# A change to a kernel

A Trainium2 kernel in Tile. Each change is traced through the code before it is run; then its result is given, and at the end why.

## The inputs

From the reference program:

~~~python
D_MODEL = 1024
BATCH = 1
SEQ = 256
DEPTH = 2
GRID_W = 64
MEM_LEN = 256
HEAD_DIM = 64
Q_BLOCK = 128
ROPE_THETA = 10000.0
LN_EPS = 1e-5
RMS_EPS = 1e-6
NA_HEADS = 4
NA_ROWS = 8
NA_COLS = 16
GQA_HEADS = 8
GQA_KV_HEADS = 2
GQA_GROUP = GQA_HEADS // GQA_KV_HEADS
MLA_HEADS = 4
MLA_Q_RANK = 256
MLA_KV_RANK = 128
MLA_NOPE = 64
MLA_ROPE = 32
MLA_V = 64
N_BRANCH = 3
A_WIDTH = NA_HEADS * HEAD_DIM
B_WIDTH = GQA_HEADS * HEAD_DIM
C_WIDTH = MLA_HEADS * MLA_V
IN_SPLITS = (A_WIDTH, A_WIDTH, A_WIDTH,
             B_WIDTH, GQA_KV_HEADS * HEAD_DIM, GQA_KV_HEADS * HEAD_DIM,
             MLA_Q_RANK, MLA_KV_RANK, MLA_ROPE,
             N_BRANCH * D_MODEL)
IN_COLS = sum(IN_SPLITS)
MEM_HEADS = 4
MEM_HEAD_DIM = D_MODEL // MEM_HEADS
D_FF = ((8 * D_MODEL // 3 + 127) // 128) * 128
N_EXPERTS = 8
TOP_K = 2
N_DENSE = (DEPTH + 1) // 2
N_MOE = DEPTH // 2
ALPHA = (2 * DEPTH) ** 0.25
BETA = (8 * DEPTH) ** -0.25
kernel_name = 'hybrid_natten_gqa_mla_moe_encoder'
~~~

The reference program's inputs, by name, type and shape:

~~~text
x: float32 [1, 256, 1024]
mem: float32 [1, 256, 1024]
emb_ln_g: float32 [1024]
emb_ln_b: float32 [1024]
w_in: float32 [2, 1024, 5024]
na_rpb: float32 [2, 4, 15, 31]
gqa_q_norm: float32 [2, 64]
gqa_k_norm: float32 [2, 64]
mla_q_norm: float32 [2, 256]
mla_kv_norm: float32 [2, 128]
mla_w_uq: float32 [2, 256, 384]
mla_w_ukv: float32 [2, 128, 512]
w_proj_a: float32 [2, 256, 1024]
w_proj_b: float32 [2, 512, 1024]
w_proj_c: float32 [2, 256, 1024]
w_out: float32 [2, 1024, 1024]
mem_wq: float32 [2, 1024, 1024]
mem_wkv: float32 [2, 1024, 2048]
mem_wo: float32 [2, 1024, 1024]
ln_g: float32 [2, 3, 1024]
ln_b: float32 [2, 3, 1024]
ffn_w_gu: float32 [1, 1024, 5632]
ffn_w_down: float32 [1, 2816, 1024]
moe_router: float32 [1, 1024, 8]
moe_w_gu: float32 [1, 8, 1024, 5632]
moe_w_down: float32 [1, 8, 2816, 1024]
~~~

## The kernel

This version passes the check below. Parts that the changes do not touch are left out, as marked.

~~~python
from contextlib import ExitStack
import numpy as np
import concourse.bass as bass
import concourse.tile as tile
from concourse import mybir
FT = mybir.dt.float32
FR = mybir.dt.float32r
BF = mybir.dt.bfloat16
I32 = mybir.dt.int32
U32 = mybir.dt.uint32
AF = mybir.ActivationFunctionType
OP = mybir.AluOpType
AX = mybir.AxisListType
PSUM = bass.MemoryType.PSUM
DEPTH, S, D, M = 2, 256, 1024, 256
GRID_W = 64
NA_ROWS, NA_COLS = 8, 16
DFF, E = 2816, 8
ALPHA = float((2 * DEPTH) ** 0.25)
LN_EPS, RMS_EPS = 1e-5, 1e-6
NEG = -1.0e30
CAP = 128
class Pack:
    def __init__(self, name, K, chunks, groups):
        self.name, self.K, self.chunks, self.groups = name, K, chunks, groups
        self.off, o = {}, 0
        for c, (c0, cn) in enumerate(chunks):
            for g, (k0, kn) in enumerate(groups):
                self.off[c, g] = o
                o += 128 * kn * cn
        self.size = o
    def host(self, w, out):
        w3 = w.reshape(self.K // 128, 128, w.shape[1])
        for c, (c0, cn) in enumerate(self.chunks):
            for g, (k0, kn) in enumerate(self.groups):
                o = self.off[c, g]
                out[o:o + 128 * kn * cn].reshape(128, kn, cn)[:] = \
                    w3[k0:k0 + kn, :, c0:c0 + cn].transpose(1, 0, 2)
def cut(a, b, n):
    return [(i, min(n, b - i)) for i in range(a, b, n)]
ALL = [(0, 8)]
P_IN = Pack("w_in", D, [(1536, 256), (1792, 160)] + cut(512, 1536, 256) + cut(0, 512, 256)
            + cut(1952, 5024, 256), ALL)
P_PROJ = Pack("w_proj", D, cut(0, 1024, 256), ALL)
P_OUT = Pack("w_out", D, cut(0, 1024, 256), ALL)
P_Q = Pack("mem_wq", D, cut(0, 1024, 256), ALL)
P_KV = Pack("mem_wkv", D, cut(0, 2048, 256), ALL)
P_O = Pack("mem_wo", D, cut(0, 1024, 256), ALL)
P_FU = Pack("ffn_gu", D, [x for j in range(0, DFF, 256) for x in ((j, 256), (DFF + j, 256))], ALL)
GUC = [x for j in range(6) for x in ((j * 512, min(512, DFF - j * 512)),
                                     (DFF + j * 512, min(512, DFF - j * 512)))]
P_GU = Pack("gu", D, GUC, cut(0, 8, 4))
P_DN = Pack("dn", DFF, cut(0, 1024, 512), cut(0, 22, 4))
MIX = [P_IN, P_PROJ, P_OUT, P_Q, P_KV, P_O]
def _rope(seq, rot):
    t = np.arange(seq)
    row = (t // GRID_W).astype(np.float32)
    col = (t % GRID_W).astype(np.float32)
    n = rot // 4
    inv = (10000.0 ** (-np.arange(n, dtype=np.float32) / np.float32(n))).astype(np.float32)
    ang = np.concatenate([row[:, None] * inv, col[:, None] * inv], axis=-1).astype(np.float32)
    c, s = np.cos(ang), np.sin(ang)
    cc = np.concatenate([c, c], 1).astype(np.float32)
    ss = np.concatenate([-s, s], 1).astype(np.float32)
    return np.ascontiguousarray(np.stack([cc, ss], 1).reshape(2, 128, 2, rot).transpose(1, 0, 2, 3))
def _bias(rpb):
    t = np.arange(S)
    r, c = t // GRID_W, t % GRID_W
    c0 = np.clip(c - NA_COLS // 2, 0, GRID_W - NA_COLS)
    inside = (c[None, :] >= c0[:, None]) & (c[None, :] < c0[:, None] + NA_COLS)
    dr = r[None, :] - r[:, None] + NA_ROWS - 1
    dc = np.clip(c[None, :] - c[:, None] + NA_COLS - 1, 0, 2 * NA_COLS - 2)
    out = np.full((DEPTH, 4, S, S), NEG, np.float32)
    out[:, :, inside] = rpb[:, :, dr[inside], dc[inside]]
    return np.ascontiguousarray(out.reshape(DEPTH, 4, 2, 128, S).transpose(0, 1, 3, 2, 4))
# ... lines 76 to 86 left out
        src = {"w_in": a["w_in"][l], "w_out": a["w_out"][l], "mem_wq": a["mem_wq"][l],
               "mem_wkv": a["mem_wkv"][l], "mem_wo": a["mem_wo"][l],
               "w_proj": np.concatenate([a["w_proj_a"][l], a["w_proj_c"][l], a["w_proj_b"][l]], 0)}
# ... lines 90 to 115 left out
def bcast(ap, off, n):
    return bass.AP(tensor=ap.tensor, offset=ap.offset + off, ap=[[0, 128], [1, n]])
def f32(ap):
    return ap.bitcast(FT)
class K:
    def __init__(self, ctx, tc, I, out):
        self.tc, self.nc, self.I, self.out = tc, tc.nc, I, out
        nc = self.nc
        P = lambda **kw: ctx.enter_context(tc.tile_pool(**kw))
        self.const = P(name="const", bufs=1)
        self.wp = P(name="wp", bufs=3)
        self.tp = P(name="tp", bufs=2)
        self.xp = P(name="xp", bufs=2)
        self.sm = P(name="sm", bufs=4)
        self.mm = P(name="mm", bufs=3, space=PSUM)
        self.ps = P(name="ps", bufs=2, space=PSUM)
        c = self.const
        self.idn = c.tile([128, 128], FT, name="idn")
        nc.sync.dma_start(self.idn, I["eye"])
        self.half = c.tile([128, 1], FT, name="half")
        nc.vector.memset(self.half, -0.5)
        self.raws, self.nraw = [self.wp], 0
        self.cuts = 4
        self.base = {}
        o = 0
# ... lines 141 to 144 left out
    def unit(self, src, base, pk, c, g):
        nc = self.nc
        cn, kn = pk.chunks[c][1], pk.groups[g][1]
        o = base + pk.off[c, g]
        n = kn * cn
        raw = self.raws[self.nraw % len(self.raws)].tile([128, n], FT, name="raw", tag="raw")
        self.nraw += 1
        nc.sync.dma_start(raw, bass.AP(tensor=src.tensor, offset=src.offset + o, ap=[[n, 128], [1, n]]))
        hi = self.wp.tile([128, kn, cn], FR, name="hi", tag="hi")
        lo = self.wp.tile([128, kn, cn], FR, name="lo", tag="lo")
# ... lines 155 to 161 left out
        return hi, lo
    def chunk(self, src, base, pk, c):
        return [(k0, kn, *self.unit(src, base, pk, c, g)) for g, (k0, kn) in enumerate(pk.groups)]
    def mix(self, pk, l, c):
        return self.chunk(self.I["wm"], self.base[pk.name, l], pk, c)
    def mm3(self, out, a, b, first, last, **kw):
        t = self.nc.tensor
        t.matmul(out, a[0], b[0], start=first, stop=False, **kw)
        t.matmul(out, a[0], b[1], start=False, stop=False, **kw)
        t.matmul(out, a[1], b[0], start=False, stop=last, **kw)
    def tm(self, ps, xT, units, t0, c0=0, cn=None, tn=128, K0=0, KT=8):
        for k0, kn, hi, lo in units:
            for k in range(kn):
                kk = k0 + k
                a = [x[:, kk, t0:t0 + tn] for x in xT]
                cols = slice(c0, hi.shape[2] if cn is None else c0 + cn)
                self.mm3(ps, a, (hi[:, k, cols], lo[:, k, cols]), kk == K0, kk == K0 + KT - 1)
    def fm(self, ps, xT, units, b, ks=range(8)):
        for k0, kn, hi, lo in units:
            for k in range(kn):
                kk = k0 + k
                if kk not in ks:
                    continue
                w = (hi[:, k, b * 128:(b + 1) * 128], lo[:, k, b * 128:(b + 1) * 128])
                self.mm3(ps, w, [x[:, kk, :] for x in xT], kk == ks[0], kk == ks[-1])
    def split(self, src, hi, lo, scale=None):
        nc = self.nc
        if scale is None:
            nc.scalar.activation(hi, src, AF.Copy)
            nc.vector.tensor_tensor(lo, src, f32(hi), op=OP.subtract)
        else:
            nc.scalar.activation(hi, src, AF.Copy, scale=scale)
            nc.vector.scalar_tensor_tensor(lo, src, scale, f32(hi), op0=OP.mult, op1=OP.subtract)
    def T8(self, name):
        return [self.tp.tile([128, 8, S], FR, name=name + s, tag="T" + s) for s in "hl"]
    def load_ln(self, i):
        gb = self.xp.tile([128, 2, D], FT, name="gb", tag="gb", bufs=1)
        self.nc.sync.dma_start(gb.rearrange("p a d -> p (a d)"), bcast(self.I["lnv"], i * 2 * D, 2 * D))
        return gb
    def rsqrt(self, out, v, n):
        self.nc.gpsimd.tensor_tensor(out, v, self.half.to_broadcast([128, n]), op=OP.pow)
    def stats(self, y, t, i):
        if t == i == 0:
            self.st = [self.sm.tile([128, 2, 6], FT, name="st") for _ in range(2)]
        self.nc.vector.bn_stats(self.st[t][:, i], y[:, t, i * 512:(i + 1) * 512])
    def ln(self, y, t, gb, out, then=None):
        nc = self.nc
        ag = self.sm.tile([128, 2], FT, name="ag")
        nc.vector.bn_aggr(ag, self.st[t])
        rs = self.sm.tile([128, 2], FT, name="rs")
# ... lines 212 to 221 left out
    def ln_all(self, y, i):
        nc = self.nc
        gb = self.load_ln(i)
        xT = self.T8("xT")
        for t in range(2):
            def transpose(j):
                p = self.ps.tile([128, 4, 128], FT, name="pt", tag="t")
                for b in range(4):
                    c = (4 * j + b) * 128
                    nc.tensor.transpose(p[:, b, :], y[:, t, c:c + 128], self.idn)
                self.split(p, *(z[:, 4 * j:4 * j + 4, t * 128:(t + 1) * 128] for z in xT))
            self.ln(y, t, gb, y, transpose)
        return xT
    def residual(self, units_of, xT, x):
        for i in range(2):
            u = [units_of(2 * i + c) for c in range(2)]
            for t in range(2):
                p = self.mm.tile([128, 2, 256], FT, name="pm", tag="mm")
                for c in range(2):
                    self.tm(p[:, c], xT, u[c], t * 128)
                self.add(x, t, i, p)
    def add(self, x, t, i, p):
        a = x[:, t, i * 512:i * 512 + 512]
        self.nc.vector.scalar_tensor_tensor(a, a, ALPHA, p, op0=OP.mult, op1=OP.add)
        self.stats(x, t, i)
    def fm_unit(self, xT, u):
        p = self.mm.tile([128, 2, S], FT, name="pm", tag="mm")
        for b in range(2):
            self.fm(p[:, b], xT, u, b)
        return p
    def tm_unit(self, xT, u):
        p = self.mm.tile([128, 2, u[0][2].shape[2]], FT, name="pm", tag="mm")
        for t in range(2):
            self.tm(p[:, t], xT, u, t * 128)
        return p
    def head(self, *a):
        self.head_out(*a[:1], self.head_p(*a[:3], *a[4:6]), a[3], a[6])
    def head_p(self, pool, q, k, scale, bias):
        nc = self.nc
        p = self.ps.tile([128, 2, S], FT, name="psc", tag="s")
        n = len(q)
        for t in range(2):
            for i in range(n):
                self.mm3(p[:, t], [z[:, t * 128:(t + 1) * 128] for z in q[i]], k[i], i == 0, i == n - 1)
        nm = self.sm.tile([128, 2], FT, name="nm")
        sm = self.sm.tile([128, 2], FT, name="sums")
        e = pool.tile([128, 2, S], FT, name="e", tag="e", bufs=3 if pool.name.startswith("cr") else 2)
        if bias is not None:
            sc = pool.tile([128, 2, S], FT, name="sc", tag="sc", bufs=2)
            nc.vector.scalar_tensor_tensor(sc, p, scale, bias, op0=OP.mult, op1=OP.add)
            src, scale = sc, 1.0
        else:
            src = p
        nc.vector.tensor_reduce(nm, src, axis=AX.X, op=OP.max, negate=True)
        if scale != 1.0:
            nc.vector.tensor_scalar(nm, nm, scale, None, op0=OP.mult)
        for t in range(2):
            nc.scalar.activation(e[:, t], src[:, t], AF.Exp, bias=nm[:, t:t + 1], scale=scale,
                                 accum_out=sm[:, t:t + 1])
        r = self.sm.tile([128, 2], FT, name="r")
        nc.vector.reciprocal(r, sm)
        for t in range(2):
            nc.vector.tensor_scalar(e[:, t], e[:, t], r[:, t:t + 1], None, op0=OP.mult)
        return e
    def head_out(self, pool, e, v, put):
        nc = self.nc
        pt = self.ps.tile([128, 2, S], FT, name="ptr", tag="t")
        for kt in range(2):
            for t in range(2):
                nc.tensor.transpose(pt[:, kt, t * 128:(t + 1) * 128], e[:, t, kt * 128:(kt + 1) * 128], self.idn)
        eT = [pool.tile([128, 2, S], FR, name="eT" + s, tag="eT" + s, bufs=2) for s in "hl"]
        self.split(pt, *eT)
        dv = v[0].shape[2]
        for j in range((dv + 127) // 128):
            w = min(128, dv)
            o = self.ps.tile([128, S], FT, name="pv", tag="o", bufs=1)
            for kt in range(2):
                self.mm3(o[:w], [z[:, kt, j * 128:j * 128 + w] for z in v], [z[:, kt, :] for z in eT],
                         kt == 0, kt == 1)
            put(j, o[:w])
    def rope(self, pool, out, x, tab, H, n):
        nc = self.nc
        h = n // 2
        cb = tab[:, 0, None, :].to_broadcast([128, H, n])
        t = pool.tile([128, H, n], FT, name="rt", tag="rt", bufs=2)
        for a, b in ((0, h), (h, 0)):
            nc.vector.tensor_tensor(t[:, :, a:a + h], x[:, :, b:b + h],
                                    tab[:, 1, None, a:a + h].to_broadcast([128, H, h]), op=OP.mult)
        nc.vector.tensor_tensor(out, x, cb, op=OP.mult)
        nc.vector.tensor_tensor(out, out, t, op=OP.add)
    def qk(self, A, name):
        return [A.tile([128, 4, S], FR, name=name + z, tag="qk" + z, bufs=3) for z in "hl"]
    def mixer(self, l, x, xT):
        nc, tc, I = self.nc, self.tc, self.I
        with tc.tile_pool(name=f"mx{l}", bufs=1) as A:
            yT = self.T8("yT")
            def put(kt, par):
                def f(j, o):
                    self.split(o, *(z[par * 64:par * 64 + 64, kt, :] for z in yT))
                return f
            cv = [A.tile([128, 2, 4, 64], FR, name="cv" + s) for s in "hl"]
            with tc.tile_pool(name=f"mc{l}", bufs=1) as B:
                cq, ck = self.latent(l, xT, cv, A, B)
            for h in range(4):
                self.head(A, [[z[:96, h] for z in cq]], [[z[:96, h] for z in ck]],
                          [z[:, :, h] for z in cv], 96 ** -0.5, None, put(2 + h // 2, h % 2))
            av = [A.tile([128, 2, 256], FR, name="av" + s) for s in "hl"]
            bv = [A.tile([128, 2, 128], FR, name="bv" + s) for s in "hl"]
            with tc.tile_pool(name=f"mb{l}", bufs=1) as B:
                bq, bk = self.grouped(l, xT, av, bv, A, B)
            for h in range(8):
                o = h // 4 * 64
                self.head(A, [[z[o:o + 64, h % 4] for z in bq]], [[z[o:o + 64, 0] for z in bk]],
                          [z[:, :, o:o + 64] for z in bv], 0.125, None, put(4 + h // 2, h % 2))
            aqk = self.qk(A, "aqk")
            for j in range(2):
                p = self.fm_unit(xT, self.mix(P_IN, l, 6 + j))
                self.split(p, *(z[:, 2 * j:2 * j + 2] for z in aqk))
            for h in range(4):
                o = h % 2 * 64
                b = A.tile([128, 2, S], FT, name="bias", tag="bias", bufs=2)
                nc.sync.dma_start(b, I["bias"][l, h])
                self.head(A, [[z[o:o + 64, h // 2] for z in aqk]], [[z[o:o + 64, 2 + h // 2] for z in aqk]],
                          [z[:, :, h * 64:h * 64 + 64] for z in av], 0.125, b, put(h // 2, h % 2))
            mT = self.T8("mT")
            with tc.tile_pool(name=f"mg{l}", bufs=2) as B:
                for c in range(4):
                    self.merge(l, c, xT, yT, mT, B)
        self.residual(lambda c: self.mix(P_OUT, l, c), mT, x)
    def latent(self, l, xT, cv, A, B):
        nc, I = self.nc, self.I
        tcc = B.tile([128, 2, 2, 32], FT, name="tcc")
        nc.sync.dma_start(tcc, I["rope_c"])
        mg = B.tile([128, 3], FT, name="mg")
        nc.sync.dma_start(mg, I["mg"][l])
        u = [self.mix(P_IN, l, c) for c in range(2)]
        raw = self.wp.tile([128, 2048], FT, name="raw", tag="raw")
        uq, ukv = raw[:, :768].rearrange("p (a n) -> p a n", a=2), raw[:, 768:1280]
        nc.sync.dma_start(uq, I["uq"][l])
        nc.sync.dma_start(ukv, I["ukv"][l])
        uqs = [B.tile([128, 2, 384], FR, name="uq" + s) for s in "hl"]
        for j in range(2):
            self.split(uq[:, j], uqs[0][:, j], uqs[1][:, j], scale=mg[:, j:j + 1])
        ukvs = [B.tile([128, 512], FR, name="ukv" + s) for s in "hl"]
        self.split(ukv, *ukvs, scale=mg[:, 2:3])
        z3 = B.tile([128, 2, 416], FT, name="z3")
        cT = [B.tile([128, 3, S], FR, name="cT" + s) for s in "hl"]
        zq = B.tile([128, 2, 4, 96], FT, name="zq")
        kf = B.tile([128, 2, 4, 96], FT, name="kf")
        kr = B.tile([128, 2, 1, 32], FT, name="kr")
        junk = B.tile([128, 256], FT, name="junk")
        cq, ck = self.qk(A, "cq"), self.qk(A, "ck")
        for c, (c0, cn) in enumerate(((0, 256), (256, 160))):
            nc.scalar.activation(z3[:, :, c0:c0 + cn], self.tm_unit(xT, u[c]), AF.Copy)
        for t in range(2):
            ts = slice(t * 128, t * 128 + 128)
            ss = self.sm.tile([128, 2], FT, name="ss")
            nc.scalar.activation(junk[:, :256], z3[:, t, :256], AF.Square, accum_out=ss[:, 0:1])
            nc.scalar.activation(junk[:, :128], z3[:, t, 256:384], AF.Square, accum_out=ss[:, 1:2])
            for j in range(2):
                nc.vector.tensor_scalar(ss[:, j:j + 1], ss[:, j:j + 1], 1.0 / (256, 128)[j], RMS_EPS,
                                        op0=OP.mult, op1=OP.add)
            rs = self.sm.tile([128, 2], FT, name="rs2")
            self.rsqrt(rs, ss, 2)
            p = self.ps.tile([128, 4, 128], FT, name="pt", tag="t")
            for j in range(3):
                nc.tensor.transpose(p[:, j, :], z3[:, t, j * 128:j * 128 + 128], self.idn)
            self.split(p[:, :3], cT[0][:, :, ts], cT[1][:, :, ts])
            p = self.ps.tile([128, 512], FT, name="pu", tag="s")
            for j in range(2):
                self.mm3(p[:, :384], [z[:, j, ts] for z in cT], [z[:, j] for z in uqs], j == 0, j == 1)
            nc.scalar.activation(zq[:, t].rearrange("p h d -> p (h d)"), p[:, :384], AF.Copy, scale=rs[:, 0:1])
            p = self.ps.tile([128, 4, 2, 64], FT, name="pu", tag="s")
            self.mm3(p.rearrange("p a b c -> p (a b c)"), [z[:, 2, ts] for z in cT], ukvs, True, True)
            nc.scalar.activation(kf[:, t, :, :64], p[:, :, 0], AF.Copy, scale=rs[:, 1:2])
            nc.scalar.activation(cv[0][:, t], p[:, :, 1], AF.Copy, scale=rs[:, 1:2])
            nc.vector.scalar_tensor_tensor(cv[1][:, t], p[:, :, 1], rs[:, 1:2], f32(cv[0][:, t]),
                                           op0=OP.mult, op1=OP.subtract)
            self.rope(B, zq[:, t, :, 64:], zq[:, t, :, 64:], tcc[:, t], 4, 32)
            self.rope(B, kr[:, t], z3[:, t, None, 384:416], tcc[:, t], 1, 32)
            nc.vector.tensor_copy(kf[:, t, :, 64:], kr[:, t].to_broadcast([128, 4, 32]))
            for src, dst in ((zq, cq), (kf, ck)):
                p = self.ps.tile([128, 4, 128], FT, name="pt", tag="t")
                for h in range(4):
                    nc.tensor.transpose(p[:96, h, :], src[:, t, h], self.idn)
                self.split(p[:96], *(z[:96, :, ts] for z in dst))
        return cq, ck
    def grouped(self, l, xT, av, bv, A, B):
        nc, I = self.nc, self.I
        gqk = B.tile([128, 4, 64], FT, name="gqk")
        nc.sync.dma_start(gqk.rearrange("p a d -> p (a d)"), bcast(I["gqk"], l * 256, 256))
        tb = B.tile([128, 2, 2, 64], FT, name="tb")
        nc.sync.dma_start(tb, I["rope_b"])
        tab = [B.tile([128, 2, 2, 64], FT, name=f"tab{i}") for i in range(2)]
        for i in range(2):
            for t in range(2):
                nc.gpsimd.tensor_tensor(tab[i][:, t], tb[:, t], gqk[:, 2 * i:2 * i + 2], op=OP.mult)
        z2 = B.tile([128, 2, 640], FT, name="z2")
        junk = B.tile([128, 640], FT, name="junk")
        for c in range(4):
            p = self.tm_unit(xT, self.mix(P_IN, l, 2 + c))
            if c == 0:
                self.split(p, *av)
            elif c < 3:
                nc.scalar.activation(z2[:, :, c * 256 - 256:c * 256], p, AF.Copy)
            else:
                nc.scalar.activation(z2[:, :, 512:], p[:, :, :128], AF.Copy)
                self.split(p[:, :, 128:], *bv)
        bq = self.qk(A, "bq")
        bk = [A.tile([128, 1, S], FR, name="bk" + s) for s in "hl"]
        for t in range(2):
            ts = slice(t * 128, t * 128 + 128)
            zt = z2[:, t].rearrange("p (h d) -> p h d", d=64)
            nc.scalar.activation(junk, z2[:, t], AF.Square)
            ss = self.sm.tile([128, 10], FT, name="ss10")
            nc.vector.tensor_reduce(ss, junk.rearrange("p (h d) -> p h d", d=64), axis=AX.X, op=OP.add)
            nc.vector.tensor_scalar(ss, ss, 1.0 / 64, RMS_EPS, op0=OP.mult, op1=OP.add)
            rs = self.sm.tile([128, 10], FT, name="rs10")
            self.rsqrt(rs, ss, 10)
            qp = B.tile([128, 4, 2, 64], FT, name="qp")
            for i, (h0, H) in enumerate(((0, 8), (8, 2))):
                self.rope(B, zt[:, h0:h0 + H], zt[:, h0:h0 + H], tab[i][:, t], H, 64)
            nc.vector.tensor_tensor(qp.rearrange("p a b d -> p b a d"),
                                    zt[:, :8].rearrange("p (b a) d -> p b a d", b=2),
                                    rs[:, :8].rearrange("p (b a) -> p b a", b=2)[:, :, :, None]
                                    .to_broadcast([128, 2, 4, 64]), op=OP.mult)
            nc.vector.tensor_tensor(zt[:, 8:], zt[:, 8:], rs[:, 8:, None].to_broadcast([128, 2, 64]), op=OP.mult)
            p = self.ps.tile([128, 4, 128], FT, name="pt", tag="t")
            for j in range(4):
                nc.tensor.transpose(p[:, j, :], qp[:, j].rearrange("p b d -> p (b d)"), self.idn)
            self.split(p, *(z[:, :, ts] for z in bq))
            p = self.ps.tile([128, 4, 128], FT, name="pt", tag="t")
            nc.tensor.transpose(p[:, 0, :], z2[:, t, 512:640], self.idn)
            self.split(p[:, 0], *(z[:, 0, ts] for z in bk))
        return bq, bk
    def merge(self, l, c, xT, yT, mT, B):
        nc = self.nc
        gt = B.tile([128, 3, 2, S], FT, name="gt")
        for i in range(3):
            nc.scalar.activation(gt[:, i], self.fm_unit(xT, self.mix(P_IN, l, 8 + 4 * i + c)), AF.Tanh, scale=0.5)
        u = self.mix(P_PROJ, l, c)
        m = B.tile([128, 2, S], FT, name="m")
        for i, ks in ((0, range(0, 2)), (1, range(4, 8)), (2, range(2, 4))):
            p = self.mm.tile([128, 2, S], FT, name="pm", tag="mm")
            for b in range(2):
                self.fm(p[:, b], yT, u, b, ks)
            if i == 0:
                nc.vector.scalar_tensor_tensor(m, gt[:, i], 1.0, p, op0=OP.add, op1=OP.mult)
            else:
                t = B.tile([128, 2, S], FT, name="mt")
                nc.vector.scalar_tensor_tensor(t, gt[:, i], 1.0, p, op0=OP.add, op1=OP.mult)
                nc.vector.tensor_tensor(m, m, t, op=OP.add)
        self.split(m, *(z[:, 2 * c:2 * c + 2] for z in mT), scale=0.5)
    def mem_start(self, l, A):
        raw = self.wp.tile([128, 8, M], FT, name="memr", tag="raw")
        self.nc.sync.dma_start(raw, self.I["memT"])
        self.mT, self.kT, self.v = ([A.tile(shape, FR, name=name + s) for s in "hl"] for name, shape in (
            ("mem", [128, 8, M]), ("mk", [128, 8, M]), ("mv", [128, 2, D])))
        self.split(raw, *self.mT)
    def mem_k(self, l, c):
        self.split(self.fm_unit(self.mT, self.mix(P_KV, l, c)), *(z[:, 2 * c:2 * c + 2] for z in self.kT))
    def mem_v(self, l, c):
        self.split(self.tm_unit(self.mT, self.mix(P_KV, l, 4 + c)),
                   *(z[:, :, c * 256:c * 256 + 256] for z in self.v))
    def cross(self, l, x, xT, A):
        for c in range(4):
            self.mem_k(l, c)
        qT = self.T8("qT")
        for c in range(4):
            self.split(self.fm_unit(xT, self.mix(P_Q, l, c)), *(z[:, 2 * c:2 * c + 2] for z in qT))
        oT = self.T8("oT")
        def out(h, e):
            def put(j, o):
                self.split(o, *(z[:, 2 * h + j, :] for z in oT))
            self.head_out(A, e, [z[:, :, h * 256:h * 256 + 256] for z in self.v], put)
        before = None
        for h in range(4):
            e = self.head_p(A, [[z[:, 2 * h + i] for z in qT] for i in range(2)],
                            [[z[:, 2 * h + i] for z in self.kT] for i in range(2)], 256 ** -0.5, None)
# ... lines 501 to 506 left out
    def ffn(self, x, xT):
        nc, tc, I = self.nc, self.tc, self.I
        with tc.tile_pool(name="ff", bufs=2) as A:
            hT = [A.tile([128, 22, S], FR, name="hT" + s, bufs=1) for s in "hl"]
            for j in range(11):
                sa = A.tile([128, 2, S], FT, name="sa")
                nc.scalar.activation(sa, self.fm_unit(xT, self.chunk(I["wf"], 0, P_FU, 2 * j)), AF.Silu)
                h = A.tile([128, 2, S], FT, name="h")
# ... lines 515 to 517 left out
            p = {(t, c): (self.ps if t else self.mm).tile([128, 512], FT, name="pd", tag="s" if t else "mm")
# ... lines 519 to 527 left out
    def route(self, x, xT, A):
        nc, I = self.nc, self.I
        wr = A.tile([128, 8, E], FT, name="wr")
        nc.sync.dma_start(wr, I["wr"])
        wrs = A.tile([128, 8, 2, E], FR, name="wrs")
        self.split(wr, wrs[:, :, 0], wrs[:, :, 1])
        ji = A.tile([128, 128], I32, name="ji")
        nc.gpsimd.iota(ji, pattern=[[1, 128]], base=0, channel_multiplier=-1)
        before = A.tile([128, 128], BF, name="before")
        nc.vector.tensor_scalar(before, ji, 0.0, None, op0=OP.is_gt)
        ones = A.tile([128, 128], BF, name="ones")
        nc.vector.memset(ones, 1.0)
        io = A.tile([128, S], FT, name="io")
        nc.gpsimd.iota(io, pattern=[[1, S]], base=0, channel_multiplier=0, allow_small_or_imprecise_dtypes=True)
        self.io = io
        sel = A.tile([128, 2, E], BF, name="sel")
        gate = A.tile([128, 2, E], FT, name="gate")
        for t in range(2):
            p = self.ps.tile([128, 2, E], FT, name="pr", tag="t")
            for k in range(8):
                for i in range(2):
                    nc.tensor.matmul(p, xT[i][:, k, t * 128:t * 128 + 128], wrs[:, k],
                                     start=k == 0 and i == 0, stop=k == 7 and i == 1)
            lg = self.sm.tile([128, 2, E], FT, name="lg")
            nc.vector.tensor_copy(lg[:, 0], p[:, 0])
            nc.vector.tensor_tensor(lg[:, 1], lg[:, 0], p[:, 1], op=OP.add)
            mx = self.sm.tile([128, 8], FT, name="mx")
            ix = self.sm.tile([128, 8], U32, name="ix")
            nc.vector.max(mx, lg[:, 1])
            nc.vector.max_index(ix, mx, lg[:, 1])
            fx = self.sm.tile([128, 8], FT, name="fx")
            nc.vector.tensor_copy(fx, ix)
            w = self.sm.tile([128, 4], FT, name="w")
# ... lines 561 to 565 left out
            oh = self.sm.tile([128, 2, E], FT, name="oh")
# ... lines 567 to 571 left out
        pos = A.tile([128, 2, E], FT, name="pos")
        for t in range(2):
            p = self.ps.tile([128, 2, E], FT, name="pr", tag="t")
# ... lines 575 to 579 left out
        p = self.ps.tile([128, 2, E], FT, name="pr", tag="t")
        for t in range(2):
            nc.tensor.matmul(p[:, 0], ones, sel[:, t], start=not t, stop=bool(t))
        most = A.tile([128, 1], FT, name="most")
        nc.vector.tensor_reduce(most, p[:, 0], axis=AX.X, op=OP.max)
        self.over = A.tile([128, 1], I32, name="over")
        nc.vector.tensor_copy(self.over, most)
        gs = A.tile([128, 2, E, 2], FR, name="gs")
        self.split(gate, gs[:, :, :, 0], gs[:, :, :, 1])
        xs = [A.tile([128, 2, D], FR, name="xs" + s) for s in "hl"]
        self.split(x, *xs)
        return pos, gs, xs
    def experts(self, c, pos, gs, xs, acc, A):
        down = None
        for e in range(E):
            if e % 2 == 0:
                pair = self.gather(c, e, pos, xs, A)
                pair["ys"] = [A.tile([128, 2, D], FR, name="ys" + s, bufs=1) for s in "hl"]
            one = dict(pair, e=e, i=e % 2, xe=[z[:, :, e % 2 * CAP:(e % 2 + 1) * CAP] for z in pair["xg"]])
            for j in range(6):
                hT = self.up(one, j, A)
                if down:
                    self.down(*down, gs, acc)
                down = (one, j, hT)
        self.down(*down, gs, acc)
    def gather(self, c, e, pos, xs, A):
        nc = self.nc
        sl = A.tile([128, 2, 2, CAP], FR, name="sl")
# ... lines 608 to 611 left out
        xg = self.T8("xg")
        p = [None, None]
        for k in range(8):
            for i in range(2):
                if k % 2 == 0:
                    p[i] = self.mm.tile([128, 2, 2 * CAP], FT, name="pg", tag="mm")
# ... lines 618 to 623 left out
        st = A.tile([128, 2, S], FR, name="st")
        p = self.ps.tile([128, 2, S], FT, name="pst", tag="t")
# ... lines 626 to 630 left out
    def up(self, x, j, A):
        nc, I = self.nc, self.I
        base = x["e"] * (P_GU.size + P_DN.size)
        n = P_GU.chunks[2 * j][1]
        nb = n // 128
        pa = self.mm.tile([128, 512], FT, name="pm", tag="mm")
        self.tm(pa[:, :n], x["xe"], self.chunk(I["we"], base, P_GU, 2 * j), 0)
        sa = A.tile([128, 512], FT, name="sa")
        nc.scalar.activation(sa[:, :n], pa[:, :n], AF.Silu)
        pg = self.mm.tile([128, 512], FT, name="pm", tag="mm")
        self.tm(pg[:, :n], x["xe"], self.chunk(I["we"], base, P_GU, 2 * j + 1), 0)
        h = A.tile([128, 512], FT, name="h")
        nc.vector.tensor_tensor(h[:, :n], sa[:, :n], pg[:, :n], op=OP.mult)
        p = self.ps.tile([128, 4, 128], FT, name="pht", tag="t")
        for b in range(nb):
            nc.tensor.transpose(p[:, b], h[:, b * 128:b * 128 + 128], self.idn)
        hT = [A.tile([128, 4, CAP], FR, name="hT" + s, bufs=3) for s in "hl"]
        self.split(p[:, :nb], *(z[:, :nb] for z in hT))
        return hT
    def down(self, x, j, hT, gs, acc):
        nc, I = self.nc, self.I
        e, i = x["e"], x["i"]
        base = e * (P_GU.size + P_DN.size) + P_GU.size
        nb = P_DN.groups[j][1]
        if j == 0:
            self.py = [self.ps.tile([128, 512], FT, name="py", tag="s") for _ in range(2)]
        for cc in range(2):
            hi, lo = self.unit(I["we"], base, P_DN, cc, j)
            for k in range(nb):
                self.mm3(self.py[cc], [z[:, k] for z in hT], (hi[:, k], lo[:, k]), j == k == 0, j == 5 and k == nb - 1)
        if j < 5:
            return
        p = self.ps.tile([128, 2], FT, name="pgt", tag="t")
        for t in range(2):
            nc.tensor.matmul(p, x["sl"][:, t, i], gs[:, t, e], start=not t, stop=bool(t))
        g2 = self.sm.tile([128, 2], FT, name="g2")
        nc.vector.tensor_copy(g2, p)
        g = self.sm.tile([128, 1], FT, name="g1")
        nc.vector.tensor_tensor(g, g2[:, 0:1], g2[:, 1:2], op=OP.add)
        ys, st = x["ys"], x["st"]
        for cc in range(2):
            self.split(self.py[cc], *(z[:, i, cc * 512:cc * 512 + 512] for z in ys), scale=g)
        if i == 0:
            return
        for t in range(2):
            for cc in range(2):
                p = self.ps.tile([128, 512], FT, name="psct", tag="t")
                for i in range(2):
                    for j in range(2):
                        nc.tensor.matmul(p, st[:, i, t * 128:t * 128 + 128], ys[j][:, i, cc * 512:cc * 512 + 512],
                                         start=i + j == 0, stop=i + j == 2)
                a = acc[:, t, cc * 512:cc * 512 + 512]
                nc.vector.tensor_tensor(a, a, p, op=OP.add)
    def finish(self, acc, A, name):
        o = self.tp.tile([128, 2, D], FT, name="o" + name, tag="Th")
        gb = self.load_ln(3 * DEPTH)
        for t in range(2):
            for i in range(2):
                self.stats(acc, t, i)
            self.ln(acc, t, gb, o)
            self.nc.sync.dma_start(self.out[t * 128:(t + 1) * 128, :], o[:, t])
    def moe(self, x, xT):
        nc, tc = self.nc, self.tc
        with tc.tile_pool(name="moec", bufs=1) as C:
# ... lines 695 to 697 left out
            with tc.tile_pool(name="moe0", bufs=2) as A:
                self.raws, self.cuts = [self.wp, self.wp, self.wp, A], 1
                self.experts(0, pos, gs, xs, acc, A)
                self.raws = [self.wp]
                self.finish(acc, A, "a")
            over = nc.values_load(self.over[0:1, 0:1], min_val=0, max_val=S)
            with tc.If(over > CAP):
                with tc.tile_pool(name="moe1", bufs=2) as A:
                    self.experts(1, pos, gs, xs, acc, A)
                    self.finish(acc, A, "b")
    def run(self):
        nc, tc, I = self.nc, self.tc, self.I
        x = self.xp.tile([128, 2, D], FT, name="x", bufs=1)
# ... lines 711 to 714 left out
        xT = self.ln_all(x, 0)
        for l in range(DEPTH):
            self.mixer(l, x, xT)
            with tc.tile_pool(name=f"cr{l}", bufs=1) as A:
# ... lines 719 to 727 left out
def build(tc, I, out):
    with ExitStack() as ctx:
        K(ctx, tc, I, out).run()
def kernel(**inputs):
    import concourse.bacc as bacc
    from concourse.bass_utils import run_bass_kernel_spmd
    nc = bacc.Bacc("TRN2", target_bir_lowering=False, num_devices=1)
    arrays = {f"in_{k}": v for k, v in lay_out(inputs).items()}
    I = {k[3:]: nc.dram_tensor(k, v.shape, mybir.dt.from_np(v.dtype), kind="ExternalInput").ap()
         for k, v in arrays.items()}
    out = nc.dram_tensor("out", (S, D), FT, kind="ExternalOutput").ap()
    with tile.TileContext(nc) as tc:
        build(tc, I, out)
    r = run_bass_kernel_spmd(nc, [arrays], core_ids=[0])
    return np.asarray(r.results[0]["out"]).reshape(1, S, D)
~~~

## The check

Each version is built for the chip and then run in the instruction-level simulator with its race detector on. The run must end, and the outputs must be finite and agree with the reference within bounds. A version can fail by a data race, a semaphore race, a deadlock, NaN or inf, wrong values, a read of memory that it has not written, or a refusal by the build. The simulator fills memory that was never written with NaN and refuses most reads of bytes that still belong to an earlier tile. Tile gives a tile its slot at its first write; tiles of one tag take their slots in the order in which the code first writes them, while other ready work may be reordered; a deadlock over slots is found when the kernel is built.

## Change 1, to the kernel above

~~~diff
--- before.py
+++ after.py
@@ -124,7 +124,8 @@
         P = lambda **kw: ctx.enter_context(tc.tile_pool(**kw))
         self.const = P(name="const", bufs=1)
         self.wp = P(name="wp", bufs=3)
-        self.tp = P(name="tp", bufs=2)
+        self.tp = P(name="tp", bufs=1)
+        self.nT = 0
         self.xp = P(name="xp", bufs=2)
         self.sm = P(name="sm", bufs=4)
         self.mm = P(name="mm", bufs=3, space=PSUM)
@@ -134,7 +135,7 @@
         nc.sync.dma_start(self.idn, I["eye"])
         self.half = c.tile([128, 1], FT, name="half")
         nc.vector.memset(self.half, -0.5)
-        self.raws, self.nraw = [self.wp], 0
+        self.raws, self.nraw = [(self.wp, "raw")], 0
         self.cuts = 4
         self.base = {}
         o = 0
@@ -147,7 +148,8 @@
         cn, kn = pk.chunks[c][1], pk.groups[g][1]
         o = base + pk.off[c, g]
         n = kn * cn
-        raw = self.raws[self.nraw % len(self.raws)].tile([128, n], FT, name="raw", tag="raw")
+        pool, tag = self.raws[self.nraw % len(self.raws)]
+        raw = pool.tile([128, n], FT, name="raw", tag=tag)
         self.nraw += 1
         nc.sync.dma_start(raw, bass.AP(tensor=src.tensor, offset=src.offset + o, ap=[[n, 128], [1, n]]))
         hi = self.wp.tile([128, kn, cn], FR, name="hi", tag="hi")
@@ -192,8 +194,9 @@
         else:
             nc.scalar.activation(hi, src, AF.Copy, scale=scale)
             nc.vector.scalar_tensor_tensor(lo, src, scale, f32(hi), op0=OP.mult, op1=OP.subtract)
-    def T8(self, name):
-        return [self.tp.tile([128, 8, S], FR, name=name + s, tag="T" + s) for s in "hl"]
+    def T8(self, name, move=1):
+        self.nT += move
+        return [self.tp.tile([128, 8, S], FR, name=name + s, tag=f"T{self.nT % 2}{s}") for s in "hl"]
     def load_ln(self, i):
         gb = self.xp.tile([128, 2, D], FT, name="gb", tag="gb", bufs=1)
         self.nc.sync.dma_start(gb.rearrange("p a d -> p (a d)"), bcast(self.I["lnv"], i * 2 * D, 2 * D))
@@ -255,8 +258,8 @@
             self.tm(p[:, t], xT, u, t * 128)
         return p
     def head(self, *a):
-        self.head_out(*a[:1], self.head_p(*a[:3], *a[4:6]), a[3], a[6])
-    def head_p(self, pool, q, k, scale, bias):
+        self.head_out(a[0], self.head_p(*a[:3], a[4]), a[3], a[5])
+    def head_p(self, pool, q, k, bias):
         nc = self.nc
         p = self.ps.tile([128, 2, S], FT, name="psc", tag="s")
         n = len(q)
@@ -268,16 +271,13 @@
         e = pool.tile([128, 2, S], FT, name="e", tag="e", bufs=3 if pool.name.startswith("cr") else 2)
         if bias is not None:
             sc = pool.tile([128, 2, S], FT, name="sc", tag="sc", bufs=2)
-            nc.vector.scalar_tensor_tensor(sc, p, scale, bias, op0=OP.mult, op1=OP.add)
-            src, scale = sc, 1.0
+            nc.vector.tensor_tensor(sc, p, bias, op=OP.add)
+            src = sc
         else:
             src = p
         nc.vector.tensor_reduce(nm, src, axis=AX.X, op=OP.max, negate=True)
-        if scale != 1.0:
-            nc.vector.tensor_scalar(nm, nm, scale, None, op0=OP.mult)
-        for t in range(2):
-            nc.scalar.activation(e[:, t], src[:, t], AF.Exp, bias=nm[:, t:t + 1], scale=scale,
-                                 accum_out=sm[:, t:t + 1])
+        for t in range(2):
+            nc.scalar.activation(e[:, t], src[:, t], AF.Exp, bias=nm[:, t:t + 1], accum_out=sm[:, t:t + 1])
         r = self.sm.tile([128, 2], FT, name="r")
         nc.vector.reciprocal(r, sm)
         for t in range(2):
@@ -303,7 +303,7 @@
         nc = self.nc
         h = n // 2
         cb = tab[:, 0, None, :].to_broadcast([128, H, n])
-        t = pool.tile([128, H, n], FT, name="rt", tag="rt", bufs=2)
+        t = pool.tile([128, H, n], FT, name="rt", tag="e", bufs=2)
         for a, b in ((0, h), (h, 0)):
             nc.vector.tensor_tensor(t[:, :, a:a + h], x[:, :, b:b + h],
                                     tab[:, 1, None, a:a + h].to_broadcast([128, H, h]), op=OP.mult)
@@ -324,7 +324,7 @@
                 cq, ck = self.latent(l, xT, cv, A, B)
             for h in range(4):
                 self.head(A, [[z[:96, h] for z in cq]], [[z[:96, h] for z in ck]],
-                          [z[:, :, h] for z in cv], 96 ** -0.5, None, put(2 + h // 2, h % 2))
+                          [z[:, :, h] for z in cv], None, put(2 + h // 2, h % 2))
             av = [A.tile([128, 2, 256], FR, name="av" + s) for s in "hl"]
             bv = [A.tile([128, 2, 128], FR, name="bv" + s) for s in "hl"]
             with tc.tile_pool(name=f"mb{l}", bufs=1) as B:
@@ -332,21 +332,21 @@
             for h in range(8):
                 o = h // 4 * 64
                 self.head(A, [[z[o:o + 64, h % 4] for z in bq]], [[z[o:o + 64, 0] for z in bk]],
-                          [z[:, :, o:o + 64] for z in bv], 0.125, None, put(4 + h // 2, h % 2))
+                          [z[:, :, o:o + 64] for z in bv], None, put(4 + h // 2, h % 2))
             aqk = self.qk(A, "aqk")
             for j in range(2):
                 p = self.fm_unit(xT, self.mix(P_IN, l, 6 + j))
-                self.split(p, *(z[:, 2 * j:2 * j + 2] for z in aqk))
+                self.split(p, *(z[:, 2 * j:2 * j + 2] for z in aqk), scale=None if j else 0.125)
             for h in range(4):
                 o = h % 2 * 64
                 b = A.tile([128, 2, S], FT, name="bias", tag="bias", bufs=2)
                 nc.sync.dma_start(b, I["bias"][l, h])
                 self.head(A, [[z[o:o + 64, h // 2] for z in aqk]], [[z[o:o + 64, 2 + h // 2] for z in aqk]],
-                          [z[:, :, h * 64:h * 64 + 64] for z in av], 0.125, b, put(h // 2, h % 2))
+                          [z[:, :, h * 64:h * 64 + 64] for z in av], b, put(h // 2, h % 2))
             mT = self.T8("mT")
             with tc.tile_pool(name=f"mg{l}", bufs=2) as B:
                 for c in range(4):
-                    self.merge(l, c, xT, yT, mT, B)
+                    self.merge(l, c, xT, yT, mT, A, B)
         self.residual(lambda c: self.mix(P_OUT, l, c), mT, x)
     def latent(self, l, xT, cv, A, B):
         nc, I = self.nc, self.I
@@ -364,46 +364,45 @@
             self.split(uq[:, j], uqs[0][:, j], uqs[1][:, j], scale=mg[:, j:j + 1])
         ukvs = [B.tile([128, 512], FR, name="ukv" + s) for s in "hl"]
         self.split(ukv, *ukvs, scale=mg[:, 2:3])
-        z3 = B.tile([128, 2, 416], FT, name="z3")
-        cT = [B.tile([128, 3, S], FR, name="cT" + s) for s in "hl"]
-        zq = B.tile([128, 2, 4, 96], FT, name="zq")
-        kf = B.tile([128, 2, 4, 96], FT, name="kf")
+        z3 = [A.tile([128, 2, n], FT, name="z3", tag="sc", bufs=2) for n in (256, 160)]
         kr = B.tile([128, 2, 1, 32], FT, name="kr")
-        junk = B.tile([128, 256], FT, name="junk")
         cq, ck = self.qk(A, "cq"), self.qk(A, "ck")
-        for c, (c0, cn) in enumerate(((0, 256), (256, 160))):
-            nc.scalar.activation(z3[:, :, c0:c0 + cn], self.tm_unit(xT, u[c]), AF.Copy)
+        for c in range(2):
+            nc.scalar.activation(z3[c], self.tm_unit(xT, u[c]), AF.Copy)
         for t in range(2):
             ts = slice(t * 128, t * 128 + 128)
             ss = self.sm.tile([128, 2], FT, name="ss")
-            nc.scalar.activation(junk[:, :256], z3[:, t, :256], AF.Square, accum_out=ss[:, 0:1])
-            nc.scalar.activation(junk[:, :128], z3[:, t, 256:384], AF.Square, accum_out=ss[:, 1:2])
-            for j in range(2):
-                nc.vector.tensor_scalar(ss[:, j:j + 1], ss[:, j:j + 1], 1.0 / (256, 128)[j], RMS_EPS,
-                                        op0=OP.mult, op1=OP.add)
+            junk = A.tile([128, 256], FT, name="junk", tag="e", bufs=2)
+            nc.scalar.activation(junk, z3[0][:, t], AF.Square, accum_out=ss[:, 0:1])
+            nc.scalar.activation(junk[:, :128], z3[1][:, t, :128], AF.Square, accum_out=ss[:, 1:2])
+            for j, (n, w) in enumerate(((256, 96.0), (128, 1.0))):
+                nc.vector.tensor_scalar(ss[:, j:j + 1], ss[:, j:j + 1], w / n, w * RMS_EPS, op0=OP.mult, op1=OP.add)
             rs = self.sm.tile([128, 2], FT, name="rs2")
             self.rsqrt(rs, ss, 2)
             p = self.ps.tile([128, 4, 128], FT, name="pt", tag="t")
             for j in range(3):
-                nc.tensor.transpose(p[:, j, :], z3[:, t, j * 128:j * 128 + 128], self.idn)
-            self.split(p[:, :3], cT[0][:, :, ts], cT[1][:, :, ts])
+                nc.tensor.transpose(p[:, j, :], z3[j // 2][:, t, j % 2 * 128:j % 2 * 128 + 128], self.idn)
+            cT = [A.tile([128, 3, 128], FR, name="cT" + s, tag="eT" + s, bufs=2) for s in "hl"]
+            self.split(p[:, :3], *cT)
+            zq = A.tile([128, 4, 96], FT, name="zq", tag="bias", bufs=2)
+            kf = A.tile([128, 4, 96], FT, name="kf", tag="bias", bufs=2)
             p = self.ps.tile([128, 512], FT, name="pu", tag="s")
             for j in range(2):
-                self.mm3(p[:, :384], [z[:, j, ts] for z in cT], [z[:, j] for z in uqs], j == 0, j == 1)
-            nc.scalar.activation(zq[:, t].rearrange("p h d -> p (h d)"), p[:, :384], AF.Copy, scale=rs[:, 0:1])
+                self.mm3(p[:, :384], [z[:, j] for z in cT], [z[:, j] for z in uqs], j == 0, j == 1)
+            nc.scalar.activation(zq.rearrange("p h d -> p (h d)"), p[:, :384], AF.Copy, scale=rs[:, 0:1])
             p = self.ps.tile([128, 4, 2, 64], FT, name="pu", tag="s")
-            self.mm3(p.rearrange("p a b c -> p (a b c)"), [z[:, 2, ts] for z in cT], ukvs, True, True)
-            nc.scalar.activation(kf[:, t, :, :64], p[:, :, 0], AF.Copy, scale=rs[:, 1:2])
+            self.mm3(p.rearrange("p a b c -> p (a b c)"), [z[:, 2] for z in cT], ukvs, True, True)
+            nc.scalar.activation(kf[:, :, :64], p[:, :, 0], AF.Copy, scale=rs[:, 1:2])
             nc.scalar.activation(cv[0][:, t], p[:, :, 1], AF.Copy, scale=rs[:, 1:2])
             nc.vector.scalar_tensor_tensor(cv[1][:, t], p[:, :, 1], rs[:, 1:2], f32(cv[0][:, t]),
                                            op0=OP.mult, op1=OP.subtract)
-            self.rope(B, zq[:, t, :, 64:], zq[:, t, :, 64:], tcc[:, t], 4, 32)
-            self.rope(B, kr[:, t], z3[:, t, None, 384:416], tcc[:, t], 1, 32)
-            nc.vector.tensor_copy(kf[:, t, :, 64:], kr[:, t].to_broadcast([128, 4, 32]))
+            self.rope(A, zq[:, :, 64:], zq[:, :, 64:], tcc[:, t], 4, 32)
+            self.rope(A, kr[:, t], z3[1][:, t, None, 128:], tcc[:, t], 1, 32)
+            nc.vector.tensor_copy(kf[:, :, 64:], kr[:, t].to_broadcast([128, 4, 32]))
             for src, dst in ((zq, cq), (kf, ck)):
                 p = self.ps.tile([128, 4, 128], FT, name="pt", tag="t")
                 for h in range(4):
-                    nc.tensor.transpose(p[:96, h, :], src[:, t, h], self.idn)
+                    nc.tensor.transpose(p[:96, h, :], src[:, h], self.idn)
                 self.split(p[:96], *(z[:96, :, ts] for z in dst))
         return cq, ck
     def grouped(self, l, xT, av, bv, A, B):
@@ -435,12 +434,13 @@
             nc.scalar.activation(junk, z2[:, t], AF.Square)
             ss = self.sm.tile([128, 10], FT, name="ss10")
             nc.vector.tensor_reduce(ss, junk.rearrange("p (h d) -> p h d", d=64), axis=AX.X, op=OP.add)
-            nc.vector.tensor_scalar(ss, ss, 1.0 / 64, RMS_EPS, op0=OP.mult, op1=OP.add)
+            nc.vector.tensor_scalar(ss[:, :8], ss[:, :8], 64 * RMS_EPS, None, op0=OP.add)
+            nc.vector.tensor_scalar(ss[:, 8:], ss[:, 8:], 1.0 / 64, RMS_EPS, op0=OP.mult, op1=OP.add)
             rs = self.sm.tile([128, 10], FT, name="rs10")
             self.rsqrt(rs, ss, 10)
-            qp = B.tile([128, 4, 2, 64], FT, name="qp")
+            qp = B.tile([128, 4, 2, 64], FT, name="qp", tag="qp")
             for i, (h0, H) in enumerate(((0, 8), (8, 2))):
-                self.rope(B, zt[:, h0:h0 + H], zt[:, h0:h0 + H], tab[i][:, t], H, 64)
+                self.rope(A, zt[:, h0:h0 + H], zt[:, h0:h0 + H], tab[i][:, t], H, 64)
             nc.vector.tensor_tensor(qp.rearrange("p a b d -> p b a d"),
                                     zt[:, :8].rearrange("p (b a) d -> p b a d", b=2),
                                     rs[:, :8].rearrange("p (b a) -> p b a", b=2)[:, :, :, None]
@@ -454,13 +454,13 @@
             nc.tensor.transpose(p[:, 0, :], z2[:, t, 512:640], self.idn)
             self.split(p[:, 0], *(z[:, 0, ts] for z in bk))
         return bq, bk
-    def merge(self, l, c, xT, yT, mT, B):
+    def merge(self, l, c, xT, yT, mT, A, B):
         nc = self.nc
         gt = B.tile([128, 3, 2, S], FT, name="gt")
         for i in range(3):
             nc.scalar.activation(gt[:, i], self.fm_unit(xT, self.mix(P_IN, l, 8 + 4 * i + c)), AF.Tanh, scale=0.5)
         u = self.mix(P_PROJ, l, c)
-        m = B.tile([128, 2, S], FT, name="m")
+        m = A.tile([128, 2, S], FT, name="m", tag="e", bufs=2)
         for i, ks in ((0, range(0, 2)), (1, range(4, 8)), (2, range(2, 4))):
             p = self.mm.tile([128, 2, S], FT, name="pm", tag="mm")
             for b in range(2):
@@ -468,7 +468,7 @@
             if i == 0:
                 nc.vector.scalar_tensor_tensor(m, gt[:, i], 1.0, p, op0=OP.add, op1=OP.mult)
             else:
-                t = B.tile([128, 2, S], FT, name="mt")
+                t = A.tile([128, 2, S], FT, name="mt", tag="sc", bufs=2)
                 nc.vector.scalar_tensor_tensor(t, gt[:, i], 1.0, p, op0=OP.add, op1=OP.mult)
                 nc.vector.tensor_tensor(m, m, t, op=OP.add)
         self.split(m, *(z[:, 2 * c:2 * c + 2] for z in mT), scale=0.5)
@@ -488,7 +488,7 @@
             self.mem_k(l, c)
         qT = self.T8("qT")
         for c in range(4):
-            self.split(self.fm_unit(xT, self.mix(P_Q, l, c)), *(z[:, 2 * c:2 * c + 2] for z in qT))
+            self.split(self.fm_unit(xT, self.mix(P_Q, l, c)), *(z[:, 2 * c:2 * c + 2] for z in qT), scale=256 ** -0.5)
         oT = self.T8("oT")
         def out(h, e):
             def put(j, o):
@@ -497,7 +497,7 @@
         before = None
         for h in range(4):
             e = self.head_p(A, [[z[:, 2 * h + i] for z in qT] for i in range(2)],
-                            [[z[:, 2 * h + i] for z in self.kT] for i in range(2)], 256 ** -0.5, None)
+                            [[z[:, 2 * h + i] for z in self.kT] for i in range(2)], None)
             self.mem_v(l, h)
             if before:
                 out(*before)
@@ -540,14 +540,18 @@
         io = A.tile([128, S], FT, name="io")
         nc.gpsimd.iota(io, pattern=[[1, S]], base=0, channel_multiplier=0, allow_small_or_imprecise_dtypes=True)
         self.io = io
+        p = self.ps.tile([2 * E, S], FT, name="plt", tag="o", bufs=1)
+        for k in range(8):
+            for i in range(2):
+                nc.tensor.matmul(p, wrs[:, k].rearrange("p a e -> p (a e)"), xT[i][:, k, :],
+                                 start=k == 0 and i == 0, stop=k == 7 and i == 1)
+        lt = A.tile([2 * E, S], FT, name="lt")
+        nc.vector.tensor_copy(lt, p)
         sel = A.tile([128, 2, E], BF, name="sel")
         gate = A.tile([128, 2, E], FT, name="gate")
         for t in range(2):
             p = self.ps.tile([128, 2, E], FT, name="pr", tag="t")
-            for k in range(8):
-                for i in range(2):
-                    nc.tensor.matmul(p, xT[i][:, k, t * 128:t * 128 + 128], wrs[:, k],
-                                     start=k == 0 and i == 0, stop=k == 7 and i == 1)
+            nc.tensor.transpose(p.rearrange("p a e -> p (a e)"), lt[:, t * 128:t * 128 + 128], self.idn[:16, :16])
             lg = self.sm.tile([128, 2, E], FT, name="lg")
             nc.vector.tensor_copy(lg[:, 0], p[:, 0])
             nc.vector.tensor_tensor(lg[:, 1], lg[:, 0], p[:, 1], op=OP.add)
@@ -587,7 +591,10 @@
         gs = A.tile([128, 2, E, 2], FR, name="gs")
         self.split(gate, gs[:, :, :, 0], gs[:, :, :, 1])
         xs = [A.tile([128, 2, D], FR, name="xs" + s) for s in "hl"]
-        self.split(x, *xs)
+        for t in range(2):
+            for i in range(2):
+                cs = slice(i * 512, i * 512 + 512)
+                self.split(x[:, t, cs], *(z[:, t, cs] for z in xs))
         return pos, gs, xs
     def experts(self, c, pos, gs, xs, acc, A):
         down = None
@@ -598,6 +605,7 @@
             one = dict(pair, e=e, i=e % 2, xe=[z[:, :, e % 2 * CAP:(e % 2 + 1) * CAP] for z in pair["xg"]])
             for j in range(6):
                 hT = self.up(one, j, A)
+                self.cuts = 1
                 if down:
                     self.down(*down, gs, acc)
                 down = (one, j, hT)
@@ -609,7 +617,7 @@
             for i in range(2):
                 nc.vector.tensor_scalar(sl[:, t, i], self.io[:, CAP * c:CAP * c + CAP], pos[:, t, e + i:e + i + 1],
                                         None, op0=OP.is_equal)
-        xg = self.T8("xg")
+        xg = self.T8("xg", 0)
         p = [None, None]
         for k in range(8):
             for i in range(2):
@@ -682,7 +690,7 @@
                 a = acc[:, t, cc * 512:cc * 512 + 512]
                 nc.vector.tensor_tensor(a, a, p, op=OP.add)
     def finish(self, acc, A, name):
-        o = self.tp.tile([128, 2, D], FT, name="o" + name, tag="Th")
+        o = self.tp.tile([128, 2, D], FT, name="o" + name, tag=f"T{self.nT % 2}h")
         gb = self.load_ln(3 * DEPTH)
         for t in range(2):
             for i in range(2):
@@ -696,9 +704,10 @@
             acc = x
             nc.vector.tensor_scalar(acc, x, ALPHA, None, op0=OP.mult)
             with tc.tile_pool(name="moe0", bufs=2) as A:
-                self.raws, self.cuts = [self.wp, self.wp, self.wp, A], 1
+                T = f"T{(self.nT + 1) % 2}"
+                self.raws = [(self.wp, "raw")] * 3 + [(A, "raw")] * 2 + [(self.tp, T + s) for s in "hl"]
                 self.experts(0, pos, gs, xs, acc, A)
-                self.raws = [self.wp]
+                self.raws = [(self.wp, "raw")]
                 self.finish(acc, A, "a")
             over = nc.values_load(self.over[0:1, 0:1], min_val=0, max_val=S)
             with tc.If(over > CAP):
~~~

### Trace

1. The hunks in order:
- `tp` goes to bufs=1, with a counter `nT`.
- `raws` becomes (pool, tag) pairs, and `unit` unpacks them.
- `T8` uses tags `T0h/T0l` and `T1h/T1l`, flipped by `move`.
- `head` and `head_p` lose `scale`. The exp scale and the `nm` multiply go.
- `rope` scratch moves to tag `e`.
- `mixer` drops the scale arguments, splits q of `aqk` with 0.125, and passes A to `merge`.
- `latent` puts z3 in tag `sc`, junk in `e`, cT in `eTh/eTl`, zq and kf in `bias`. Factor 96 goes into `ss`.
- `grouped` gives q columns `ss + 64*eps`, tags `qp`, and runs rope in A.
- `merge` puts m in `e` and mt in `sc`.
- `cross` scales q at its split.
- `route` computes transposed logits in PSUM tag `o`, adds SBUF `lt` and a transpose, and splits xs in four.
- `experts` sets `cuts = 1` after the first `up`. `gather` uses `T8("xg", 0)`. `finish` uses the current tag. `moe` has seven raw entries.

2. T tags in order. The first `ln_all` makes nT=1, xT in T1. yT has nT=2, T0. mT has nT=3, T1, the slot of a live xT. Question: does mT's first write, at the end of `merge` c=0, wait for ever on the gate reads of xT in c=1..3? With m0 blocked at its split, m0 and m1 fill the two `e` slots. gt0 and gt1 are consumed by their products, so gt2 takes gt0's slot. For c=2 the i=0 product waits for an m slot and holds one `mm` slot. The i=1 and i=2 products write two `mt` tiles, which fit the two `sc` slots and free their PSUM.

3. Continuing: gt3 takes gt1's slot, and its three `fm_unit` calls run on the two remaining `mm` slots. The weights of proj 2 are released when its matmuls end, so the weight ring moves on. After gate 3, xT has no reader left and mT gets T1. These steps need exactly two m, two mt, two gt and three mm slots, and the new code has `tag="e", bufs=2` and `tag="sc", bufs=2`. Earlier holders of `e` and `sc` are head tiles, whose release needs no `mm` slot and no mT. No cycle.

4. Later flips: the cross xT takes T0 (yT done), qT T1 (mT read by `residual` before), oT T0. oT's first write follows the four q projections, the last reads of that xT (k uses `self.mT`). The next `ln_all` takes T1, qT's slot, whose score matmuls are finished before the residual. The run lines are partly left out, but the alternation is the same for either parity: at `moe` the last xT has the current tag and oT the other.

5. In `moe` the raws use the other tag `T`, whose last holder is oT, already consumed. Each is at most 4*512*4 = 8192 bytes, the slot size. xg uses the current tag, one slot. First pair: xT's reader in the printed code is `route`. Second pair (e=2): xg waits for `up(e=1, j=5)`, which precedes the gather in code. The deferred `down(e=1, j=5)` reads hT, sl, st and ys, not xg. `finish` writes o, 8192 bytes, after the last `up`. In the `If` body xg follows o's output DMA. No circular wait.

6. Raw rotation: seven entries, three wp slots, two A slots, one each in T?h and T?l. Each raw is read by its own conversion and freed. `self.cuts` stays 4 for the first `up`; the conversion lines in `unit` are left out. That unit has kn=4 and n=2048, against kn=8 and n=2048 already run with cuts 4; even a cut along kn gives one k each.

7. Scales. Chunk 6 of P_IN is columns 0..255, A's q; chunk 7 is k, so `None if j else 0.125` scales q only. MLA: (96*ss/256 + 96*eps)^-0.5 = 96^-0.5 * rms^-1, applied to zq only; column 1 has w=1. Rope is linear. GQA: (ss + 64*eps)^-0.5 = 0.125 * rms^-1 on columns 0..7, and 8..9 keep 1/64. Cross: 1/16 on q. Then `nm = -max(src)` and exp with scale 1 match. The biased branch adds the mask to scaled scores, as before. `head` receives six arguments, `a[4]` bias and `a[5]` put: correct.

8. `latent` indices. z3[0] is 256 wide, z3[1] 160. Transposes: j=0 gives z3[0] 0:128, j=1 z3[0] 128:256, j=2 z3[1] 0:128. The rope part is `z3[1][:, t, None, 128:]`, 32 wide. All columns are written by the two Copies. cT is [128,3,128], per t, read as `z[:, j]` and `z[:, 2]` in the same t. kf gets :64 from ScalarE and 64: from the kr copy before its transposes. zq is whole.

9. Shared tags there: `bias` order zq0, kf0, zq1, kf1, and zq1 waits for the t=0 transposes, earlier in code. `e` order junk, rt, rt per t, each short-lived. `sc` holds both z3 tiles throughout, with no third `sc` request until the A heads. Sizes: rt at most 8*64*4 = 2048, equal to e; cT and zq 1536. bufs agree at 2 because the pool is named `mx`. Closed.

10. `route`: lhsT is [128,16], rhs [128,256], out [16,256] fp32 = 1 KiB, inside one bank. Tag `o` is an existing bank, total 2+2+1+3 = 8. The start flag is only on k=0, i=0 and covers the whole output. VectorE evacuates to `lt`, all 16 partitions. The transpose takes [16,128] with a [16,16] identity to [128,16], filling the pr tile: columns 0..7 hi, 8..15 lo, the order `lg` reads. The products summed are the same ones.

11. Space in moe, bytes: const 544, wp 73728, tp 32768, xp 16384, sm about 2944, route tiles with `lt` 1024 about 20576 if in `moec`, moe0 61440 (raw 16384, ys 16384, sl, st, sa, h 4096 each, hT 12288). Sum 208384 against the about 208 KiB that the Trainium skill's SBUF page gives as usable. About 4,400 remain; tiles on the left-out lines are not counted, and the growth is only 1024. Elsewhere the mixer shrinks and tp stays 32 KiB.

12. The xs split in four covers t=0,1 and both 512 halves, before x is scaled by ALPHA. The added engine forms (tensor_tensor with one PSUM input, a scaled split from PSUM) have legal operands.

13. Weighing: no fault found. The riskiest new access is mT in xT's only slot, closed by the two-slot `e` and `sc` tags that let every gate run first. Small residual risks are SBUF space and the hidden `cuts` lines. The forecast is a pass.

Verdict before the run: it passes the check (chance of passing: 86 in 100).

### Result

The version passed the check.

## Why change 1 passed

A near version deadlocked:

~~~text
DeadlockException: Deadlock detected!
Tile gb_3946 (needed by I-3947, InstDMACopy from kernel.py::202) is waiting for a slot of tag 'gb' (without tag= or offset=, a tile's tag is its name) of pool 'xp' (bufs=1); all of that tag's slots are held by gb_2703.
Tile rt_326 (needed by I-327, InstTensorTensor from kernel.py::308) is waiting for a slot of tag 'sc' of pool 'mx0' (bufs=2); all of that tag's slots are held by z3_186, z3_187.
Tile pm_1171 (needed by I-1172, InstMatmult from kernel.py::171) is waiting for a slot of tag 'mm' of pool 'mm' (bufs=3); all of that tag's slots are held by pm_640, pm_700, pm_760.
[cut]
~~~

From that version to this one:

~~~diff
--- before.py
+++ after.py
@@ -304,5 +304,5 @@
         h = n // 2
         cb = tab[:, 0, None, :].to_broadcast([128, H, n])
-        t = pool.tile([128, H, n], FT, name="rt", tag="sc", bufs=2)
+        t = pool.tile([128, H, n], FT, name="rt", tag="e", bufs=2)
         for a, b in ((0, h), (h, 0)):
             nc.vector.tensor_tensor(t[:, :, a:a + h], x[:, :, b:b + h],
~~~

The place that could break is `latent`. It now puts both z3 tiles in tag `sc`, `bufs=2`, and each is read again at t=1: `z3[0]` by the Squares and transposes, `z3[1]` also by the `kr` rope. So both slots stay held past the first rope at t=0.

The rope scratch in the passing version has `tag="e", bufs=2`. Within `latent` it meets only `junk` and the other rt, and each is freed by its last access: the second Square, which writes `junk`, or the add in `rope`. Those accesses wait at most for earlier tiles of the tag, never for a later one.

The near version differs in that one tag. Its message names the pair: rt_326 waits for `sc` in `mx0`, whose slots are held by z3_186 and z3_187. The `kr` rope reads of `z3[1]` write into rt tiles that come after rt_326 in the tag's order. The t=1 transposes of `z3[0]` write a `t` tile that follows the t=0 tile holding the transposed zq, which needs the blocked rope. Nothing can release either slot. The waits of pm_1171 and gb_3946 are likely downstream.

The deciding rule is that tiles of one tag are first written in code order and wait for a release. It comes from the stated check and the message. The build finds the cycle, so no program reaches a chip.

The trace in hindsight. The forecast was right. Step 9 decided it: z3 holds `sc` throughout, "with no third `sc` request until the A heads", and `e` carries short-lived junk and rt. The final step ranked mT as riskier, though the run shows only the rt placement breaking.

Step 3 is false in "need exactly two m, two mt, two gt and three mm slots". With two mt slots, two mm slots suffice: one is held by the blocked i=0 product of c=2, and the other serves the remaining units in turn. Its no-cycle finding stands.

The space sum in step 11 recounts to 208384. Steps 4 and 6 touched left-out lines of `run` and `unit`; the pass settles those doubts, and the space doubt, for the simulator.

To carry over. When scratch tiles are moved into shared tags, list the tiles already holding each tag and their last reads; if long-lived tiles fill all its slots and their remaining reads depend on the new tile, it deadlocks.
